# A change to a kernel

A Trainium2 kernel in Tile. Each change is traced through the code before it is run; then its result is given, and at the end why.

## The inputs

From the reference program:

~~~python
D_MODEL = 1024
BATCH = 1
SEQ = 128
DEPTH = 2
DEC_BATCH = 1
DEC_SEQ = 512
PAST_LEN = 128
GRID_W = 64
ROPE_BASE = 10000.0
EPS = 1e-6
NEG_INF = -1e30
Q_BLOCK = 128
N_BRANCH = 4
BRANCH_W = 256
A_HEADS = 4
A_KV_HEADS = 2
A_GROUP = A_HEADS // A_KV_HEADS
A_HD = 64
A_WINDOW = 128
A_SCALE = A_HD ** -0.5
B_HEADS = 4
B_Q_RANK = 192
B_KV_RANK = 128
B_NOPE = 64
B_ROPE = 32
B_VD = 64
B_SCALE = (B_NOPE + B_ROPE) ** -0.5
C_GROUPS = 4
C_GW = 64
C_WINDOWS = (2, 4, 8, 16)
D_HEADS = 4
D_DK = 64
D_DV = 64
D_CONV = 5
D_CHUNK = 64
FF_RAW = -(-8 * D_MODEL // 3)
D_FF = -(-FF_RAW // 256) * 256
IN_SIZES = (A_HEADS * A_HD, A_KV_HEADS * A_HD, A_KV_HEADS * A_HD,
            B_Q_RANK, B_KV_RANK, B_ROPE,
            C_GROUPS * C_GW,
            D_HEADS * (2 * D_DK + D_DV), D_HEADS * D_DV, 2 * D_HEADS, 2 * D_HEADS,
            N_BRANCH * D_MODEL)
P_IN = sum(IN_SIZES)
kernel_name = 'hybrid_prefix_diffusion_step'
~~~

The reference program's inputs, by name, type and shape:

~~~text
x_prompt: float32 [1, 128, 1024]
x_sample: float32 [1, 512, 1024]
cache_a_k: float32 [1, 2, 128, 2, 64]
cache_a_v: float32 [1, 2, 128, 2, 64]
cache_b_ckv: float32 [1, 2, 128, 128]
cache_b_krope: float32 [1, 2, 128, 32]
state_d_fwd: float32 [1, 2, 4, 64, 64]
state_d_bwd: float32 [1, 2, 4, 64, 64]
c: float32 [1, 1024]
c_ctx: float32 [1024]
w_mod: float32 [2, 1024, 6144]
b_mod: float32 [2, 6144]
g_pre1: float32 [2, 1024]
g_post1: float32 [2, 1024]
g_pre2: float32 [2, 1024]
g_post2: float32 [2, 1024]
w_in: float32 [2, 1024, 6256]
a_sink: float32 [2, 4]
b_g_cq: float32 [2, 192]
b_g_ckv: float32 [2, 128]
b_w_uq: float32 [2, 192, 384]
b_w_ukv: float32 [2, 128, 512]
c_w_pool: float32 [2, 4, 64, 64]
c_scale: float32 [2, 256]
d_conv: float32 [2, 5, 768]
d_a_log: float32 [2, 2, 4]
d_dt_bias: float32 [2, 2, 4]
d_g_norm: float32 [2, 64]
w_br: float32 [2, 4, 256, 1024]
w_o: float32 [2, 1024, 1024]
w_up: float32 [2, 1024, 5632]
w_down: float32 [2, 2816, 1024]
~~~

## The kernel

This version passes the check below. Parts that the changes do not touch are left out, as marked.

~~~python
from itertools import chain
import numpy as np
import concourse.bass as bass
import concourse.tile as tile
from concourse import mybir
F32 = mybir.dt.float32
F32R = mybir.dt.float32r
I32 = mybir.dt.int32
AF = mybir.ActivationFunctionType
ALU = mybir.AluOpType
AX = mybir.AxisListType
PSUM = mybir.MemoryType.PSUM if hasattr(mybir, "MemoryType") else bass.MemoryType.PSUM
D = 1024
KT = 8
NS = 512
NTOK = 640
NT = 5
DEPTH = 2
HV = ((0, 320), (320, 320))
D_FF = 2816
FT = D_FF // 128
FGROUPS = ((0, 8), (8, 15), (15, 22))
BQ, BKV = 192, 128
EPS = 1e-6
A_SC = 64 ** -0.5
B_SC = 96 ** -0.5
C_AQ, C_AK, C_TM, C_CIN, C_QKV, C_Z, C_AB, C_GATE = 0, 256, 384, 864, 1120, 1888, 2144, 2160
NEG = -1e30
BLK = 32
MSTR = 129 * 128
SLOT = 1280
TG = 648
PRI = 4000
BG = 3
CONV_POOL = ()
O_ID, O_LE, O_GE = 0, 128, 256
O_LVL = 384
O_ONE = O_LVL + 128
CW = O_ONE + 128
O_GT, O_LT = CW, CW + 128
O_AM = CW + 256
O_PA, O_PB = O_AM + 256, O_AM + 384
CALL = O_PB + 32
RS_S1 = -2.0 ** (-1 / 3)
RS_S0 = -(3 / 8 * 2.0 ** (-1 / 3)) ** 0.2
RS_F = RS_S0 ** 2, RS_S1 ** 2
RS_SEED = 1597463007.0 - 2.0 ** 31 + float(np.log2(-RS_S0)) * 2.0 ** 23
def host_constants():
# ... lines 49 to 72 left out
    for dim, o in ((64, 0), (32, 2)):
# ... lines 74 to 78 left out
        if dim == 64:
            rope[:, 0], rope[:, 1] = np.tile(cs, (2, 1)), np.tile(sn, (2, 1))
# ... lines 81 to 87 left out
            rc[(gi % 2) * 64:(gi % 2) * 64 + 64, gi // 2, o:o + T] = (np.float32(1) / (hi - lo).astype(np.float32))
    return c, rope, rc
def bc(ap, axis, n):
    a = ap.unsqueeze(axis)
    shape = list(a.shape)
    shape[axis] = n
    return a.to_broadcast(shape)
class Step:
    def __init__(self, nc, tc, pools, I, O):
        self.nc, self.tc, self.I, self.O = nc, tc, I, O
        self.sb, self.psp, self.dr = pools
        self.n = 0
        self.dma = nc.sync
        self.bg = None
    def name(self, s):
        self.n += 1
        return f"{s}_{self.n}"
    BUFS = dict(raw=2, whi=3, wlo=3, acc=4, tg=2, cv=2, oh=4, X=2, T=2, U=4, V=2, P=2, dt=2, st=4)
    PSB = dict(g=3, s=2, c=1, t=1, o=1)
    def t(self, tag, shape, dt=F32, bufs=None):
        n = self.name(tag)
        return self.sb.tile(list(shape), dt, name=n, tag=tag, bufs=bufs or self.BUFS.get(tag, 1))
    def ps(self, tag):
        return self.psp.tile([128, 512], F32, name=self.name("ps" + tag), tag="ps" + tag, bufs=self.PSB[tag])
    def mm(self, out, lhsT, rhs, start=True, stop=True):
        self.nc.tensor.matmul(out, lhsT, rhs, start=start, stop=stop, skip_group_check=True)
    def tr(self, out, in_):
        k = in_.shape[0]
        base = in_.base_partition() if hasattr(in_, "base_partition") else 0
        self.nc.tensor.transpose(out, in_, self.ident[base:base + k, base:base + k])
    def wchunk(self, parts, a, b, tags=("whi", "wlo")):
        nc = self.nc
        raw = self.t("raw", [128, 1024])
        rv = raw[:, :a * b].rearrange("p (a b) -> p a b", b=b)
        for sl, src in parts:
            self.dma.dma_start(rv[:, :, sl], src)
        hi, lo = (self.t(t, [128, 1024 if t[0] == "w" else SLOT], F32R)[:, :a * b] for t in tags)
        nc.scalar.activation(hi, raw[:, :a * b], AF.Copy)
        nc.vector.tensor_tensor(lo, raw[:, :a * b], hi, op=ALU.subtract)
        return hi.rearrange("p (a b) -> p a b", b=b), lo.rearrange("p (a b) -> p a b", b=b)
    def wchunk1(self, src):
        nc = self.nc
        raw = self.t("raw", [128, 1024])[:, :512]
        self.dma.dma_start(raw, src.rearrange("p k c -> p (k c)"))
        w = self.t("oh", [128, SLOT], F32R)[:, :1024].rearrange("p (a c) -> p a c", a=2)
        nc.scalar.activation(w[:, 0, :], raw, AF.Copy)
        nc.vector.tensor_tensor(w[:, 1, :], raw, w[:, 0, :], op=ALU.subtract)
        return w[:, 0:1, :], w[:, 1:2, :]
    def split(self, hi, lo, src, scale=None):
        nc = self.nc
        if scale is None:
            nc.scalar.activation(hi, src, AF.Copy)
            nc.vector.tensor_tensor(lo, src, hi, op=ALU.subtract)
        else:
            nc.scalar.activation(hi, src, AF.Copy, scale=scale)
            nc.vector.scalar_tensor_tensor(lo, src, scale, hi, op0=ALU.mult, op1=ALU.subtract)
    def fm(self, outs, w, h, nk, halves=(0, 1)):
        (whi, wlo), (hhi, hlo) = w, h
        for hf in halves:
            out, (o, sz) = outs[hf], HV[hf]
            for k in range(nk):
                for y, (wt, ht) in enumerate(((whi, hhi), (whi, hlo), (wlo, hhi))):
                    self.mm(out, wt(k), ht(k)[:, o:o + sz], k == 0 and y == 0, k == nk - 1 and y == 2)
    def fm_h(self, wch, hh, bank="g", outs=None, halves=(0, 1)):
        whi, wlo = wch
        if outs is None:
            outs = [self.ps(bank)[:, :320] for _ in HV]
        self.fm(outs, (lambda k: whi[:, k, :], lambda k: wlo[:, k, :]),
                (lambda k: hh[0][:, k, :], lambda k: hh[1][:, k, :]), KT, halves)
        return outs
    def tmm(self, out, w, kws, hs, khs, tok, first, last):
        whi, wlo = w
        hhi, hlo = hs
        n = len(kws)
        for x, (kw, kh) in enumerate(zip(kws, khs)):
            a, b = hhi(kh)[:, tok * 128:tok * 128 + 128], hlo(kh)[:, tok * 128:tok * 128 + 128]
            for y, (l, r) in enumerate(((a, whi[:, kw, :]), (a, wlo[:, kw, :]), (b, whi[:, kw, :]))):
                self.mm(out, l, r, first and x == 0 and y == 0, last and x == n - 1 and y == 2)
    def follow(self, ins, prev):
        self.tc.add_manual_dep(ins.ins, prev.ins.name,
                               mybir.DependencyInfo(mybir.DependencyClass.Sync, mybir.DependencyReason.DATA),
                               reason="order")
    def rsqrt(self, dst, ss, scale, eps=EPS):
        nc = self.nc
        sh = list(dst.shape)
# ... lines 173 to 175 left out
        def square():
            if sh[1:] == [1]:
                nc.vector.tensor_scalar(u, y, y, v, op0=ALU.mult, op1=ALU.mult)
            else:
                nc.vector.tensor_tensor(u, y, y, op=ALU.mult)
                nc.vector.tensor_tensor(u, u, v, op=ALU.mult)
        nc.vector.tensor_scalar(v, ss, scale, eps, op0=ALU.mult, op1=ALU.add)
        nc.vector.tensor_scalar(y.bitcast(I32), v.bitcast(I32), -0.5, RS_SEED, op0=ALU.mult, op1=ALU.add)
        square()
# ... lines 185 to 203 left out
    def mod_begin(self, l):
        I = self.I
        M = dict(l=l, ga=self.dr.tile([2, 2, 1024], F32, name=self.name("ga")))
        M["gp"] = self.t("gp", [128, 2, KT], bufs=2)
        for w, n in enumerate(("g_pre1", "g_pre2")):
            self.dma.dma_start(M["gp"][:, w, :], I[n][l].rearrange("(k p) -> p k", p=128))
        M["A"] = self.t("modA", [128, 2, 2, KT], bufs=2)
        M["B"] = self.t("modB", [128, 2, 2, KT], bufs=2)
        return M
    def mod_bias(self, l, g):
        row = self.t("cv", [128, TG])[:, :512]
        for j in range(4):
            self.dma.dma_start(row[32 * j:32 * j + 32, :],
                               self.I["b_mod"][l, g * 2048 + j * 512:g * 2048 + j * 512 + 512].partition_broadcast(32))
        return row
    def mod_group(self, M, g, bank, tr_tag, tags=("raw",)):
        nc, I, l = self.nc, self.I, M["l"]
        pb = self.ps(bank)
        row = self.mod_bias(l, g) if g == 0 else None
        n = 0
        for k in range(KT):
            for hf in range(2):
                tg = tags[n % len(tags)]
                n += 1
                raw = self.t(tg, [128, 1024 if tg == "raw" else SLOT])[:, :1024]
# ... lines 229 to 237 left out
        yield
    def mod_group_v(self, M, g, bank, tr_tag):
        nc, I, l = self.nc, self.I, M["l"]
        pb = self.ps(bank)
        for j in range(4):
            acc = self.t("P", [128, SLOT])[:, :1024].rearrange("p (s c) -> p s c", s=2)
# ... lines 244 to 260 left out
    def mod_finish(self, M, g, pb, row, tr_tag):
# ... lines 262 to 268 left out
        for kind, which, j0 in ops:
# ... lines 270 to 278 left out
        if g:
# ... lines 280 to 286 left out
            for jj in range(2):
                self.dma.dma_start(M["ga"][g - 1, :, jj * 512:jj * 512 + 512], gr[32 * (j0 + jj):32 * (j0 + jj) + 2, :])
    def prenorm(self, i, x, M, which, hh):
        nc = self.nc
        s = 0 if i < 4 else 1
        xn = self.t("P", [128, SLOT])[:, :1024]
        ss = self.t("ss", [128, 1], bufs=4)
        r = self.t("rr", [128, 1], bufs=4)
        nc.scalar.activation(xn, x, AF.Square, accum_out=ss)
        self.rsqrt(r, ss, 1.0 / D)
        nc.scalar.activation(xn, x, AF.Copy, scale=r)
        tps = [self.ps("t"), self.ps("c")]
        h32 = xn.rearrange("p (k t) -> p k t", k=KT)
        for k in range(KT):
            self.tr(tps[k // 4][:, (k % 4) * 128:(k % 4) * 128 + 128], h32[:, k, :])
        sl = slice(i * 128, i * 128 + 128)
        for q in range(2):
            for k in range(4 * q, 4 * q + 4):
                a, b = M["A"][:, which, s, k:k + 1], M["B"][:, which, s, k:k + 1]
                tp = tps[q][:, (k % 4) * 128:(k % 4) * 128 + 128]
                if k % 2:
                    nc.scalar.activation(h32[:, k, :], tp, AF.Identity, bias=b, scale=a)
                else:
                    nc.vector.tensor_scalar(h32[:, k, :], tp, a, b, op0=ALU.mult, op1=ALU.add)
            ks = slice(4 * q, 4 * q + 4)
            nc.scalar.activation(hh[0][:, ks, sl], h32[:, ks], AF.Copy)
            eng = nc.gpsimd if q == 0 else nc.vector
            eng.tensor_tensor(hh[1][:, ks, sl], h32[:, ks], hh[0][:, ks, sl], op=ALU.subtract)
    def first_norm(self, x_in, hh, mod, M):
        nc = self.nc
        xt = [self.t("X", [128, 2 * SLOT]).rearrange("p (k t) -> p k t", k=4) for _ in range(2)]
        for i in range(NT):
            x = self.x_load(x_in, i)
            xn = self.t("P", [128, SLOT])[:, :1024]
            ss = self.t("ss", [128, 1], bufs=4)
            r = self.t("rr", [128, 1], bufs=4)
            nc.scalar.activation(xn, x, AF.Square, accum_out=ss)
            self.rsqrt(r, ss, 1.0 / D)
            nc.scalar.activation(xn, x, AF.Copy, scale=r)
            tps = [self.ps("t"), self.ps("c")]
            for k in range(KT):
                self.tr(tps[k // 4][:, (k % 4) * 128:(k % 4) * 128 + 128], xn[:, k * 128:k * 128 + 128])
            for q, cp in enumerate((nc.scalar.copy, nc.vector.tensor_copy)):
                cp(xt[q][:, :, i * 128:i * 128 + 128], tps[q].rearrange("p (k t) -> p k t", k=4))
            for _ in range(3):
                next(mod, None)
        for _ in mod:
            pass
        pre = [self.tm_chunk(0, c) for c in range(2)]
        for k in range(KT):
            v = xt[k // 4][:, k % 4, :]
# ... lines 338 to 342 left out
            eng.tensor_tensor(hh[1][:, k, :], v, hh[0][:, k, :], op=ALU.subtract)
        return pre
    def new_h(self):
        return self.t("hhi", [128, KT, NTOK], F32R), self.t("hlo", [128, KT, NTOK], F32R)
    def load_G(self, M, which):
        out = []
        for s in range(2):
            g = self.t("oh", [128, SLOT])[:, :1024]
            self.dma.dma_start(g, M["ga"][which, s].partition_broadcast(128))
            out.append(g)
        return out
    def layer_consts(self, l):
        nc, I, dma = self.nc, self.I, self.dma
        L = {}
# ... lines 357 to 381 left out
        L["taps"] = taps
        return L
    def w_in(self, l, c0, n):
        return self.I["w_in"][l][:, c0:c0 + n].rearrange("(k p) c -> p k c", p=128)
    def tm_chunk(self, l, c):
        ks = slice(2 * c, 2 * c + 2)
        return self.wchunk([(slice(0, 480), self.w_in(l, C_TM, 480)[:, ks, :]),
                            (slice(480, 496), self.w_in(l, C_AB, 16)[:, ks, :])], 2, 496)
    def proj_tm(self, l, hh, pre):
        tmx = self.t("X", [128, 2 * SLOT])
        hs = (lambda k: hh[0][:, k, :], lambda k: hh[1][:, k, :])
        ps = [self.ps(t) for t in "gggss"]
        for c in range(4):
            ch = pre[c] if c < len(pre) else self.tm_chunk(l, c)
            for i in range(NT):
                self.tmm(ps[i][:, :496], ch, (0, 1), hs, (2 * c, 2 * c + 1), i, c == 0, c == 3)
        out = []
        for i in range(NT):
            t = tmx[:, i * 496:i * 496 + 496]
            self.nc.scalar.copy(t, ps[i][:, :496])
            out.append(t)
        ab = tmx[:, :NT * 496].rearrange("p (i c) -> p i c", c=496)[:, :, 480:496]
        return out, ab
    def fm_tile(self, l, hh, c0):
        ch = self.wchunk([(slice(0, 128), self.w_in(l, c0, 128))], KT, 128)
        r = self.fm_h(ch, hh)
        if self.bg:
            for _ in range(BG):
                next(self.bg, None)
        return r
    def mixer_c(self, l, hh, L):
        nc = self.nc
        W = 680
        rc = self.t("V", [128, SLOT])[:, :1280].rearrange("p (a t) -> p a t", a=2)
        self.dma.dma_start(rc, self.I["rcnt"])
        hi = self.t("oh", [128, SLOT], F32R)[:, :1280].rearrange("p (a t) -> p a t", a=2)
        lo = self.t("oh", [128, SLOT], F32R)[:, :1280].rearrange("p (a t) -> p a t", a=2)
        for a in range(2):
            ps = self.fm_tile(l, hh, C_CIN + a * 128)
            x = self.t("T", [128, SLOT])
            wp = x[:, 704:832]
            nc.gpsimd.memset(wp, 0.0)
            for g in range(2):
                self.dma.dma_start(wp[64 * g:64 * g + 64, 64 * g:64 * g + 64], self.I["c_w_pool"][l, 2 * a + g])
            for s, n in ((0, 8), (520, 16), (664, 16)):
                nc.gpsimd.memset(x[:, s:s + n], 0.0)
            nc.scalar.copy(x[:, 8:328], ps[0])
            nc.scalar.copy(x[:, 328:520], ps[1][:, :192])
            nc.scalar.copy(x[:, 536:664], ps[1][:, 192:320])
            r = self.t("P", [128, SLOT])
            nc.vector.memset(r[:, 664:680], 0.0)
            n1 = 679
            nc.vector.tensor_tensor(r[:, :n1], x[:, :n1], x[:, 1:n1 + 1], op=ALU.add)
            if a == 0:
                steps = ((64, 128, 2),)
            else:
                steps = ((0, 128, 2), (0, 128, 4), (64, 128, 8))
            for p0, p1, d in steps:
                n1 = 680 - 2 * d
                nc.vector.tensor_tensor(r[p0:p1, :n1], r[p0:p1, :n1], r[p0:p1, d:n1 + d], op=ALU.add)
            y = self.t("P", [128, SLOT])
            for g in range(2):
                w = (2, 4, 8, 16)[2 * a + g]
                sl = slice(64 * g, 64 * g + 64)
                for o, b, n in ((0, 8, NS), (NS, 536, 128)):
                    nc.vector.tensor_tensor(y[sl, o:o + n], r[sl, b - w // 2:b - w // 2 + n], rc[sl, a, o:o + n], op=ALU.mult)
            for o, b, n in ((0, 8, NS), (NS, 536, 128)):
                nc.vector.tensor_tensor(y[:, o:o + n], y[:, o:o + n], x[:, b:b + n], op=ALU.subtract)
            for o, n in HV:
                p = self.ps("t")[:, :320]
                self.mm(p, wp, y[:, o:o + n])
                nc.scalar.activation(hi[:, a, o:o + n], p, AF.Copy, scale=L["csc"][:, a:a + 1])
                nc.vector.scalar_tensor_tensor(lo[:, a, o:o + n], p, L["csc"][:, a:a + 1], hi[:, a, o:o + n],
                                               op0=ALU.mult, op1=ALU.subtract)
        return hi, lo
    def mixer_a(self, l, hh, L, tm):
        nc, I, O = self.nc, self.I, self.O
        q = self.t("T", [128, SLOT]).rearrange("p (g t) -> p g t", g=2)
        sl1 = self.t("T", [128, SLOT])
        qr = sl1[:, :1024].rearrange("p (g t) -> p g t", g=2)
        ck, cvt = sl1[:, 1024:1152], sl1[:, 1152:1280]
        sl2 = self.t("U", [128, SLOT])
# ... lines 464 to 468 left out
        for g in range(2):
            ch = self.wchunk([(slice(0, 64), wq[:, :, g * 64:g * 64 + 64]),
                              (slice(64, 128), wq[:, :, 128 + g * 64:192 + g * 64])], KT, 128)
            ps = self.fm_h(ch, hh)
            for p, (o, n) in zip(ps, HV):
                nc.scalar.copy(q[:, g, o:o + n], p)
        ps = self.fm_tile(l, hh, C_AK)
        for p, (o, n) in zip(ps, HV):
            nc.scalar.copy(k[:, o:o + n], p)
        self.dma.dma_start(ckt, I["cache_a_k"][0, l].rearrange("t h d -> t (h d)"))
        self.dma.dma_start(cvt, I["cache_a_v"][0, l].rearrange("t h d -> t (h d)"))
# ... lines 480 to 497 left out
        for i in range(NT):
            if i < 4:
                kb = [j for j in (i - 1, i + 1, i) if 0 <= j < 4]
                nb = len(kb) + 1
            else:
                kb, nb = [4], 1
            W = nb * 128
            qs = slice(i * 128, i * 128 + 128)
            for h in range(4):
# ... lines 507 to 529 left out
                for c in range(nb):
                    self.tr(tp[:, c * 128:c * 128 + 128], pt[:, c * 128:c * 128 + 128])
                nc.scalar.copy(pT[:, :W], tp[:, :W])
                vs = slice(64 * (h // 2), 64 * (h // 2) + 64)
                if h % 2 == 0:
                    opv = self.ps("o")
                po = opv[64 * (h % 2):64 * (h % 2) + 64, 0:128]
                for c in range(nb):
                    v = cvt[:, vs] if (i < 4 and c == nb - 1) else tm[kb[c]][:, vs]
                    self.mm(po, v, pT[:, c * 128:c * 128 + 128], c == 0, c == nb - 1)
                if h % 2:
                    ov = opv[:, 0:128]
                    nc.scalar.copy(hi[:, h // 2, qs], ov)
                    self.a_done = nc.vector.tensor_tensor(lo[:, h // 2, qs], ov, hi[:, h // 2, qs], op=ALU.subtract)
        return hi, lo
    def mixer_b(self, l, L, tm):
        nc, I, O = self.nc, self.I, self.O
        ss = self.t("b_ss", [128, NT, 2])
        rr = self.t("b_rr", [128, NT, 2])
        for i in range(NT):
# ... lines 550 to 586 left out
        R = slice(64, 96)
# ... lines 588 to 602 left out
        def rope(dst, src):
            p = self.ps("t")
            self.mm(p[R, :], permB[R, :], src)
            tmp = self.t("dt", [128, 512])
            nc.vector.tensor_tensor(tmp[R, :NS], p[R, :], rpt[R, 1, :], op=ALU.mult)
            nc.gpsimd.tensor_tensor(dst, src, rpt[R, 0, :], op=ALU.mult)
            nc.vector.tensor_tensor(dst, dst, tmp[R, :NS], op=ALU.add)
# ... lines 610 to 618 left out
        for h in range(4):
# ... lines 620 to 630 left out
            for o, n in ((0, 512), (512, 256)):
                p = self.ps("s")
                self.mm(p[0:64, :n], wukv[:, h * 128:h * 128 + 64], ckvT[:, o:o + n])
                self.follow(nc.scalar.copy(kc[0:64, o:o + n], p[0:64, :n]), self.a_done)
            self.follow(nc.gpsimd.tensor_copy(kc[R, :], krc[R, :768]), self.a_done)
            ob, oc = 64 * (h % 2), h // 2
# ... lines 637 to 641 left out
            for i in range(NT):
# ... lines 643 to 667 left out
                for c in range(min(4, W // 128)):
                    self.tr(tp[:, c * 128:c * 128 + 128], pt[:, c * 128:c * 128 + 128])
                nc.scalar.copy(pT[:, :min(W, 512)], tp[:, :min(W, 512)])
                if W > 512:
                    self.tr(po[:, 128:256], pt[:, 512:640])
                    nc.vector.tensor_copy(pT[:, 512:640], po[:, 128:256])
                for c, j in enumerate(vl):
                    self.mm(po[o2, :128], vb[:, j, vs], pT[:, c * 128:c * 128 + 128], c == 0, c == len(vl) - 1)
                nc.scalar.copy(hi[o2, oc, qs], po[o2, :128])
                nc.vector.tensor_tensor(lo[o2, oc, qs], po[o2, :128], hi[o2, oc, qs], op=ALU.subtract)
        return hi, lo
    def gdn_scalars(self, L, ab):
        nc = self.nc
        G = {}
# ... lines 682 to 717 left out
            nc.scalar.activation(kg[:, :, d * 4:d * 4 + 4], pv[:, 2 + d], AF.Exp)
        nc.scalar.activation(el, pv[:, 4], AF.Exp)
        nc.vector.tensor_tensor(kg, kg, be, op=ALU.mult)
        return dict(be=be, g2=g2.bitcast(F32), eg=eg, kg=kg, el=el)
    def proj_d(self, l, hh, L):
        nc = self.nc
        for pr in range(2):
            for w in range(3):
                ps = self.fm_tile(l, hh, C_QKV + w * 256 + pr * 128)
                x = self.t("tg", [128, TG])
                for s, n in ((0, 2), (514, 2), (644, 4)):
                    nc.gpsimd.memset(x[:, s:s + n], 0.0)
                nc.scalar.copy(x[:, 2:322], ps[0])
                nc.scalar.copy(x[:, 322:514], ps[1][:, :192])
                nc.scalar.copy(x[:, 516:644], ps[1][:, 192:320])
                a = self.t("cv", [128, TG])
                tp = L["taps"][:, w * 2 + pr, :]
                eng = nc.gpsimd if w in CONV_POOL else nc.vector
                eng.tensor_scalar(a[:, :642], x[:, 0:642], tp[:, 0:1], None, op0=ALU.mult)
                for j in range(1, 5):
                    eng.scalar_tensor_tensor(a[:, :642], x[:, j:j + 642], tp[:, j:j + 1], a[:, :642], op0=ALU.mult, op1=ALU.add)
                nc.scalar.activation(x[:, 0:642], a[:, :642], AF.Tanh, scale=0.5)
                nc.vector.scalar_tensor_tensor(a[:, :642], x[:, 0:642], 1.0, a[:, :642], op0=ALU.add, op1=ALU.mult)
                self.dma.dma_start(self.xd[l, pr, w, :, 0:512], a[:, 0:512])
                self.dma.dma_start(self.xd[l, pr, w, :, 512:640], a[:, 514:642])
        for pr in range(2):
            ps = self.fm_tile(l, hh, C_Z + pr * 128)
            sz = self.t("tg", [128, TG])
            for p, (o, n) in zip(ps, HV):
                nc.scalar.activation(sz[:, o:o + n], p, AF.Tanh, scale=0.5)
                nc.vector.scalar_tensor_tensor(sz[:, o:o + n], sz[:, o:o + n], 1.0, p, op0=ALU.add, op1=ALU.mult)
            self.dma.dma_start(self.xd[l, pr, 3], sz[:, 0:640])
    def mixer_d(self, l, L, G, pr, hi, lo):
        nc, I, O = self.nc, self.I, self.O
        v4 = lambda t: t.rearrange("p i (h c) -> p i h c", h=2)
        qk = self.t("V", [128, SLOT]).rearrange("p (a i c) -> p a i c", a=2, c=128)
        vv = self.t("V", [128, SLOT])[:, :640].rearrange("p (i c) -> p i c", c=128)
        qh_, kh_ = qk[:, 0], qk[:, 1]
        for w, dst in enumerate((qh_, kh_, vv)):
# ... lines 757 to 764 left out
            if w < 2:
                sq = self.t("P", [128, SLOT])[:, :640].rearrange("p (i c) -> p i c", c=128)
                nc.scalar.activation(sq, dst, AF.Square)
                ss = self.t("d_ss", [128, 10], bufs=2)
                rr = self.t("d_rr", [128, 10], bufs=2)
                nc.vector.tensor_reduce(ss, sq.rearrange("p i (h c) -> p (i h) c", c=64), axis=AX.X, op=ALU.add)
                self.rsqrt(rr, ss, 0.25)
                nc.vector.tensor_scalar(rr, rr, 0.5 * 64 ** -0.5 if w == 0 else 0.5, None, op0=ALU.mult)
                xv = dst.rearrange("p i (h c) -> p (i h) c", c=64)
# ... lines 774 to 776 left out
        XT = Xm.rearrange("p d (i h) c -> p d h i c", h=2)
        aT = self.t("X", [128, 2 * SLOT]).rearrange("p (d h i c) -> p d h i c", d=2, h=2, c=128)
        for i in range(NT):
# ... lines 780 to 783 left out
            eD, mb, kq = w[:, 0:512], w[:, 512:1024], w[:, 1024:1280]
            nc.scalar.copy(kq, p[:, :256])
            dp = self.ps("o")
            for d in range(2):
# ... lines 788 to 808 left out
        U, tmp = (x.rearrange("p (r c) -> p r c", c=BLK) for x in (pb, pt))
        blocks = lambda z: (z.rearrange("(b q) -> b q", q=BLK * 129)[:, :BLK * 128]
                            .rearrange("b (r c) -> b r c", c=128)[:, :, 0:BLK])
        P = slice(0, 40), slice(64, 104)
# ... lines 813 to 840 left out
        for d in range(2):
            tt = self.t("TU"[d], [128, SLOT])
            TT = tt.rearrange("p (m c) -> p m c", c=128)
            T = self.t("TU"[d], [128, SLOT]).rearrange("p (m c) -> p m c", c=128)
# ... lines 845 to 856 left out
                p = self.ps("to"[d])[:, :n * 128].rearrange("p (m c) -> p m c", c=128)
# ... lines 858 to 870 left out
                p = self.ps("to"[d])[:, :n * 64].rearrange("p (m c) -> p m c", c=64)
# ... lines 872 to 879 left out
            for i in range(NT):
# ... lines 881 to 885 left out
                self.tr(p[:, 256:384], kq[:, i, 128:256])
                nc.scalar.copy(uw[:, i, :], p[:, 0:256])
                nc.vector.tensor_copy(kq[:, i, 128:256], p[:, 256:384])
        seen = set()
        St = [None, None]
        H = slice(0, 64), slice(64, 128)
        for n in range(NT):
            for d in range(2):
# ... lines 894 to 901 left out
                S = St[d]
                pc = self.ps("c" if d == 0 else "o")
                vp = self.t("vp", [128, 128], bufs=2)
                if S is not None:
                    self.mm(pc[:, 0:128], uw[:, i, 128:256], S)
                    nc.vector.tensor_tensor(vp, uw[:, i, 0:128], pc[:, 0:128], op=ALU.subtract)
# ... lines 908 to 912 left out
                for h in range(2):
                    new = pc[H[h], 128 + 64 * h:192 + 64 * h]
                    if S is not None:
                        nc.vector.scalar_tensor_tensor(S2[H[h], H[h]], S[H[h], H[h]],
                                                       G["el"][H[h], i, d * 2 + pr:d * 2 + pr + 1], new,
                                                       op0=ALU.mult, op1=ALU.add)
                    else:
                        nc.vector.tensor_copy(S2[H[h], H[h]], new)
                if S is not None:
                    self.mm(pc[:, 256:384], kq[:, i, 128:256], S, True, False)
                for h in range(2):
                    self.mm(pc[:, 256 + 64 * h:320 + 64 * h], aT[:, d, h, i, :], vp[:, H[h]], S is None, True)
                if i not in seen:
                    nc.scalar.copy(ob[:, i, :], pc[:, 256:384])
                else:
                    nc.vector.tensor_tensor(ob[:, i, :], ob[:, i, :], pc[:, 256:384], op=ALU.add)
                seen.add(i)
                St[d] = S2
                if n == 0:
                    for h in range(2):
                        self.dma.dma_start(O["new_state_d_fwd" if d == 0 else "new_state_d_bwd"][0, l, 2 * pr + h],
                                           S2[H[h], H[h]])
        sz = self.t("cv", [128, TG])
        self.dma.dma_start(sz[:, 0:640], self.xd[l, pr, 3])
        sq = self.t("P", [128, SLOT])[:, :640]
        of = ob.rearrange("p i c -> p (i c)")
        nc.scalar.activation(sq, of, AF.Square)
        ss = self.t("o_ss", [128, 10], bufs=2)
        rr = self.t("o_rr", [128, 10], bufs=2)
        nc.vector.tensor_reduce(ss, sq.rearrange("p (n c) -> p n c", c=64), axis=AX.X, op=ALU.add)
        self.rsqrt(rr, ss, 1.0 / 64)
        ov = of.rearrange("p (n c) -> p n c", c=64)
        nc.vector.tensor_tensor(ov, ov, bc(rr, 2, 64), op=ALU.mult)
        p, p1 = self.ps("t"), self.ps("o")
        for i in range(NT):
            self.tr(p[:, i * 128:i * 128 + 128] if i < 4 else p1[:, 0:128], ob[:, i, :])
        nc.vector.scalar_tensor_tensor(sz[:, 0:512], p, L["gn"], sz[:, 0:512], op0=ALU.mult, op1=ALU.mult)
        nc.vector.scalar_tensor_tensor(sz[:, 512:640], p1[:, 0:128], L["gn"], sz[:, 512:640], op0=ALU.mult, op1=ALU.mult)
        self.split(hi[:, pr, :], lo[:, pr, :], sz[:, 0:640])
    def gate(self, l, hh, m, n):
        gp = self.fm_tile(l, hh, C_GATE + m * D + n * 128)
        tg = self.t("tg", [128, TG])[:, :NTOK]
        for p, (o, sz) in zip(gp, HV):
            self.nc.scalar.activation(tg[:, o:o + sz], p, AF.Tanh, scale=0.5)
        return tg
    def gates_ahead(self, l, hh, m):
        for n in range(KT):
            self.dma.dma_start(self.gd[l, n], self.gate(l, hh, m, n))
    def gates(self, l, hh, m, br, acc, first, mix, ahead=False):
        nc = self.nc
        wb = {}
        for n in range(KT):
            if n % 4 == 0:
                wb = self.wchunk([(slice(0, 512), self.I["w_br"][l, m][:, n * 128:n * 128 + 512]
                                   .rearrange("(k p) c -> p k c", p=128))], 2, 512)
            if ahead:
                tg = self.t("tg", [128, TG])[:, :NTOK]
                self.dma.dma_start(tg, self.gd[l, n])
            else:
                tg = self.gate(l, hh, m, n)
            bp = [self.ps("g")[:, :320] for _ in HV]
            cs = slice((n % 4) * 128, (n % 4) * 128 + 128)
            self.fm(bp, (lambda k: wb[0][:, k, cs], lambda k: wb[1][:, k, cs]),
                    (lambda k: br[0][:, k, :], lambda k: br[1][:, k, :]), 2)
            a = acc[n // 2][:, n % 2, :]
            for p, (o, sz) in zip(bp, HV):
                dst = a if first else tg
                nc.vector.scalar_tensor_tensor(dst[:, o:o + sz], tg[:, o:o + sz], 1.0, p, op0=ALU.add, op1=ALU.mult)
            if not first:
                nc.gpsimd.tensor_tensor(a, a, tg, op=ALU.add)
            if mix is not None:
                mh, ml = mix[n]
                self.split(mh, ml, a, 0.5)
    def x_load(self, src, i):
        x = self.t("V", [128, SLOT])[:, :1024]
        self.dma.dma_start(x, src(i))
        return x
    def out_proj(self, l, mix, M, xsrc, xdst, hh2):
        nc = self.nc
        G = self.load_G(M, 0)
        hs = (lambda k: mix[k][0], lambda k: mix[k][1])
        w = self.I["w_o"][l].rearrange("(k p) c -> p k c", p=128)
        ps = [self.ps(t) for t in "gggss"]
        for c in range(4):
            ch = self.wchunk([(slice(0, 512), w[:, 2 * c:2 * c + 2, 0:512])], 2, 512)
            for i in range(NT):
                self.tmm(ps[i], ch, (0, 1), hs, (2 * c, 2 * c + 1), i, c == 0, c == 3)
        t0, ss = [], []
        for i in range(NT):
            if i % 2 == 0:
                tt = self.t("acc", [128, SLOT])
            t = tt[:, (i % 2) * 512:(i % 2) * 512 + 512]
            nc.scalar.copy(t, ps[i])
            s = self.t("o_s2", [128, 2], bufs=6)
            j = self.t("tg", [128, TG])[:, :NTOK]
            nc.scalar.activation(j[:, :512], t, AF.Square, accum_out=s[:, 0:1])
            t0.append(t)
            ss.append(s)
        chs = [self.wchunk([(slice(0, 512), w[:, 2 * c:2 * c + 2, 512:1024])], 2, 512,
                           ("whi", "wlo") if c < 3 else ("oh", "oh")) for c in range(4)]
        for i in range(NT):
            p = self.ps("g")
            for c in range(4):
                self.tmm(p, chs[c], (0, 1), hs, (2 * c, 2 * c + 1), i, c == 0, c == 3)
            x = self.post(i, t0[i], p, ss[i], G, xsrc, xdst, M, 1, hh2)
        head = self.ffn_head(l, hh2)
        self.prenorm(4, x, M, 1, hh2)
        return head
    def post(self, i, t0, t1, s, G, xsrc, xdst, M, which, hh2):
        nc = self.nc
        x = self.x_load(xsrc, i)
        g = G[0 if i < 4 else 1]
        j = self.t("tg", [128, TG])[:, :NTOK]
        nc.scalar.activation(j[:, :512], t1, AF.Square, accum_out=s[:, 1:2])
        r = self.t("rr", [128, 1], bufs=4)
        sa = self.t("ss", [128, 1], bufs=4)
        nc.vector.tensor_tensor(sa, s[:, 0:1], s[:, 1:2], op=ALU.add)
        self.rsqrt(r, sa, 1.0 / D)
        nc.vector.scalar_tensor_tensor(t0, t0, r, g[:, 0:512], op0=ALU.mult, op1=ALU.mult)
        nc.vector.scalar_tensor_tensor(j[:, :512], t1, r, g[:, 512:1024], op0=ALU.mult, op1=ALU.mult)
        nc.gpsimd.tensor_tensor(x[:, 0:512], x[:, 0:512], t0, op=ALU.add)
        nc.vector.tensor_tensor(x[:, 512:1024], x[:, 512:1024], j[:, :512], op=ALU.add)
        self.dma.dma_start(xdst(i), x)
        if hh2 is not None and i < 4:
            self.prenorm(i, x, M, which, hh2)
        return x
    def up_chunk(self, l, c0):
        return self.wchunk([(slice(0, 128), self.I["w_up"][l][:, c0:c0 + 128].rearrange("(k p) c -> p k c", p=128))], KT, 128)
    def ffn_head(self, l, hh):
        head = {}
        for n, up in ((0, 0), (0, 1), (1, 0)):
            ch = self.up_chunk(l, up * D_FF + n * 128)
            p = self.ps("s" if up else "g")[:, :320]
            self.fm_h(ch, hh, outs=[p, None], halves=(0,))
            head[n, up] = ch, p
        return head
    def ffn(self, l, hh, head, M, Mn, xsrc, xdst, hh2, filler):
        step = lambda: next(filler, None) if filler is not None else None
        nc, I = self.nc, self.I
        wd = I["w_down"][l].rearrange("(k p) c -> p k c", p=128)
        ys = []
        G = None
        for gi, (f0, f1) in enumerate(FGROUPS):
            nf = f1 - f0
            parts = {}
            for nm in ("hi", "lo"):
                if nm == "hi":
                    tl = [self.t("X", [128, 2 * SLOT], F32R)[:, :2560].rearrange("p (a t) -> p a t", a=4) for _ in range(2)]
                else:
                    tl = [self.t(tg, [128, SLOT], F32R)[:, :1280].rearrange("p (a t) -> p a t", a=2)
                          for tg in ("T", "T", "U", "U")]
                per = 4 if nm == "hi" else 2
                parts[nm] = [tl[n // per][:, n % per, :] for n in range(nf)]
            for n in range(nf):
                gu = []
                for up in range(2):
                    bank = "s" if up else "g"
                    if gi == 0 and (n, up) in head:
                        ch, p = head[n, up]
                        outs = [p, self.ps(bank)[:, :320]]
                        self.fm_h(ch, hh, outs=outs, halves=(1,))
                    else:
                        outs = self.fm_h(self.up_chunk(l, up * D_FF + (f0 + n) * 128), hh, bank)
                    gu.append(outs)
                    step()
                gp, up = gu
                s = self.t("tg", [128, TG])[:, :NTOK]
                for p, (o, sz) in zip(gp, HV):
                    nc.scalar.activation(s[:, o:o + sz], p, AF.Silu)
                for p, (o, sz) in zip(up, HV):
                    nc.vector.tensor_tensor(s[:, o:o + sz], s[:, o:o + sz], p, op=ALU.mult)
                self.split(parts["hi"][n], parts["lo"][n], s)
            hs = (lambda k: parts["hi"][k], lambda k: parts["lo"][k])
            kc = [(k, min(k + 2, nf)) for k in range(0, nf, 2)]
            last = gi == len(FGROUPS) - 1
            for half in range(2):
                co = half * 512
                mk = lambda a, b: self.wchunk([(slice(0, 512), wd[:, f0 + a:f0 + b, co:co + 512])], b - a, 512)
                if gi == 0 and half == 0:
                    for i in range(NT):
                        if i < 4:
                            ys.append(self.t("acc", [128, SLOT])[:, :1024])
                        else:
                            ys.append(self.t("oh", [128, SLOT])[:, :1024])
                if last and half == 1:
                    G = self.load_G(M, 1)
                    chs = [mk(a, b) if b - a == 2 else self.wchunk1(wd[:, f0 + a:f0 + b, co:co + 512]) for a, b in kc]
                    for i in range(NT):
                        p = self.ps("g")
                        for ci, (a, b) in enumerate(kc):
                            self.tmm(p, chs[ci], range(b - a), hs, range(a, b), i, ci == 0, ci == len(kc) - 1)
                        y = ys[i]
                        nc.vector.tensor_tensor(y[:, 512:], y[:, 512:], p, op=ALU.add)
                        x = self.post(i, y[:, :512], y[:, 512:], self.ffs[i], G, xsrc, xdst, Mn, 0, hh2)
                    if hh2 is not None:
                        self.prenorm(4, x, Mn, 0, hh2)
                else:
                    ps = [self.ps(b) for b in ("ssctg" if half == 0 else "ggssc")]
                    for ci, (a, b) in enumerate(kc):
                        ch = mk(a, b)
                        step()
                        for i in range(NT):
                            self.tmm(ps[i], ch, range(b - a), hs, range(a, b), i, ci == 0, ci == len(kc) - 1)
                    for i in range(NT):
                        y = ys[i][:, co:co + 512]
                        if gi == 0:
                            nc.scalar.copy(y, ps[i])
                        else:
                            nc.vector.tensor_tensor(y, y, ps[i], op=ALU.add)
                    if last:
                        self.ffs = []
                        for i in range(NT):
                            s = self.t("o_s2", [128, 2], bufs=6)
                            j = self.t("tg", [128, TG])[:, :NTOK]
                            nc.scalar.activation(j[:, :512], ys[i][:, :512], AF.Square, accum_out=s[:, 0:1])
                            self.ffs.append(s)
    def run(self):
        nc, I, O, tc = self.nc, self.I, self.O, self.tc
# ... lines 1131 to 1137 left out
        xs = self.dr.tile([2, NTOK, D], F32, name="xs")
        n = 10 * MSTR
        self.z1 = [self.dr.tile([n], F32, name=f"z1_{d}") for d in range(2)]
        self.z2 = [[self.dr.tile([n], F32, name=f"z2_{d}_{w}") for w in range(2)] for d in range(2)]
        self.xd = self.dr.tile([DEPTH, 2, 4, 128, NTOK], F32, name="xd")
        self.gd = self.dr.tile([DEPTH, KT, 128, NTOK], F32, name="gd")
        M = self.mod_begin(0)
        mod0 = self.mod_group(M, 0, "o", "s", ("T", "U", "U"))
        def x_in(i):
            return I["x_sample"][0, i * 128:i * 128 + 128] if i < 4 else I["x_prompt"][0]
        def y_out(i):
            return O["y_sample"][0, i * 128:i * 128 + 128] if i < 4 else O["y_prompt"][0]
        def x_mid(w):
            return lambda i: xs[w, i * 128:i * 128 + 128]
        hh = self.new_h()
        pre = self.first_norm(x_in, hh, mod0, M)
        self.dma.dma_start(cst[:, O_LE:CW], I["cst"][:, O_LE:CW])
        raw = self.t("cv", [128, TG])[:, :256]
        self.dma.dma_start(raw, I["cst"][:, O_GT:O_GT + 256])
        tri = self.t("tri", [128, 256], F32R)
        nc.scalar.copy(tri, raw)
        self.tri = tri[:, 0:128], tri[:, 128:256]
        self.cGT, self.cLT = (x.bitcast(F32) for x in self.tri)
        zt = self.t("X", [128, 2 * SLOT])
        nc.gpsimd.memset(zt, 0.0)
        for d in range(2):
            for w in range(2):
                self.dma.dma_start(self.z2[d][w].rearrange("(p q) -> p q", p=128), zt[:, :n // 128])
        xsrc = x_in
        for l in range(DEPTH):
            tm, ab = self.proj_tm(l, hh, pre if l == 0 else [])
            L = self.layer_consts(l)
            G = self.gdn_scalars(L, ab)
# ... lines 1171 to 1195 left out
            hh = self.new_h()
            head = self.out_proj(l, mix, M, xsrc, x_mid(0), hh)
            Mn = None
            filler = None
            if l + 1 < DEPTH:
                Mn = self.mod_begin(l + 1)
                filler = chain(*(self.mod_group_v(Mn, g, "o", "t") for g in range(3)))
            nh = self.new_h() if l + 1 < DEPTH else None
            dst = x_mid(1) if l + 1 < DEPTH else y_out
            self.ffn(l, hh, head, M, Mn, x_mid(0), dst, nh, filler)
            xsrc, hh, M = x_mid(1), nh, Mn
_INS = ["x_prompt", "x_sample", "cache_a_k", "cache_a_v", "cache_b_ckv", "cache_b_krope", "state_d_fwd", "state_d_bwd",
# ... lines 1208 to 1210 left out
_OUTS = [("y_prompt", (1, 128, 1024)), ("y_sample", (1, 512, 1024)), ("new_cache_a_k", (1, 2, 128, 2, 64)),
# ... lines 1212 to 1214 left out
def kernel(**inputs):
# ... lines 1216 to 1223 left out
    for name, a in arrays.items():
        I[name[3:]] = nc.dram_tensor(name, a.shape, mybir.dt.from_np(a.dtype), kind="ExternalInput").ap()
    for name, shape in _OUTS:
        O[name] = nc.dram_tensor(f"out_{name}", shape, F32, kind="ExternalOutput").ap()
    with tile.TileContext(nc) as tc:
        with tc.tile_pool(name="sb", bufs=1) as sb, \
                tc.tile_pool(name="ps", bufs=1, space=bass.MemoryType.PSUM) as psp, \
                tc.tile_pool(name="dr", bufs=1, space=bass.MemoryType.DRAM) as dr:
# ... lines 1232 to 1235 left out
~~~

## The check

Each version is built for the chip and then run in the instruction-level simulator with its race detector on. The run must end, and the outputs must be finite and agree with the reference within bounds. A version can fail by a data race, a semaphore race, a deadlock, NaN or inf, wrong values, a read of memory that it has not written, or a refusal by the build. The simulator fills memory that was never written with NaN and refuses most reads of bytes that still belong to an earlier tile. Tile gives a tile its slot at its first write; tiles of one tag take their slots in the order in which the code first writes them, while other ready work may be reordered; a deadlock over slots is found when the kernel is built. The race detector takes semaphore waits and drains, with what follows from them, as order. Queue order serves between TensorE's matmuls and transposes, except in the row-tile case below; on another engine it does not order a compute instruction's write after an earlier compute instruction's read, whatever the distance. It also counts as data races, when nothing orders them, two engines on one PSUM bank and 32-partition quadrant, reads included; two matmuls from different row tiles of one tiling mode into one bank and quadrant; and two Pool instructions in which different Q7 cores both read or both write the same 16 partitions, the cores being counted from each operand's start partition. A wait on an engine's compute instruction covers its earlier compute instructions. Most reads of SBUF or PSUM bytes last written under another tensor's name are refused, padding included.

## Change 1, to the kernel above

~~~diff
--- before.py
+++ after.py
@@ -16,7 +16,7 @@
 NTOK = 640
 NT = 5
 DEPTH = 2
-HV = ((0, 320), (320, 320))
+HV = ((0, 384), (384, 256))
 D_FF = 2816
 FT = D_FF // 128
 FGROUPS = ((0, 8), (8, 15), (15, 22))
@@ -97,6 +97,7 @@
         self.nc, self.tc, self.I, self.O = nc, tc, I, O
         self.sb, self.psp, self.dr = pools
         self.n = 0
+        self.late = []
         self.dma = nc.sync
         self.bg = None
     def name(self, s):
@@ -151,7 +152,7 @@
     def fm_h(self, wch, hh, bank="g", outs=None, halves=(0, 1)):
         whi, wlo = wch
         if outs is None:
-            outs = [self.ps(bank)[:, :320] for _ in HV]
+            outs = [self.ps(bank)[:, :n] for _, n in HV]
         self.fm(outs, (lambda k: whi[:, k, :], lambda k: wlo[:, k, :]),
                 (lambda k: hh[0][:, k, :], lambda k: hh[1][:, k, :]), KT, halves)
         return outs
@@ -394,6 +395,8 @@
         for c in range(4):
             ch = pre[c] if c < len(pre) else self.tm_chunk(l, c)
             for i in range(NT):
+                if i == 3 and self.late:
+                    self.late.pop(0)()
                 self.tmm(ps[i][:, :496], ch, (0, 1), hs, (2 * c, 2 * c + 1), i, c == 0, c == 3)
         out = []
         for i in range(NT):
@@ -425,9 +428,9 @@
                 self.dma.dma_start(wp[64 * g:64 * g + 64, 64 * g:64 * g + 64], self.I["c_w_pool"][l, 2 * a + g])
             for s, n in ((0, 8), (520, 16), (664, 16)):
                 nc.gpsimd.memset(x[:, s:s + n], 0.0)
-            nc.scalar.copy(x[:, 8:328], ps[0])
-            nc.scalar.copy(x[:, 328:520], ps[1][:, :192])
-            nc.scalar.copy(x[:, 536:664], ps[1][:, 192:320])
+            nc.scalar.copy(x[:, 8:392], ps[0])
+            nc.scalar.copy(x[:, 392:520], ps[1][:, :128])
+            nc.scalar.copy(x[:, 536:664], ps[1][:, 128:256])
             r = self.t("P", [128, SLOT])
             nc.vector.memset(r[:, 664:680], 0.0)
             n1 = 679
@@ -448,7 +451,7 @@
             for o, b, n in ((0, 8, NS), (NS, 536, 128)):
                 nc.vector.tensor_tensor(y[:, o:o + n], y[:, o:o + n], x[:, b:b + n], op=ALU.subtract)
             for o, n in HV:
-                p = self.ps("t")[:, :320]
+                p = self.ps("t")[:, :n]
                 self.mm(p, wp, y[:, o:o + n])
                 nc.scalar.activation(hi[:, a, o:o + n], p, AF.Copy, scale=L["csc"][:, a:a + 1])
                 nc.vector.scalar_tensor_tensor(lo[:, a, o:o + n], p, L["csc"][:, a:a + 1], hi[:, a, o:o + n],
@@ -727,9 +730,9 @@
                 x = self.t("tg", [128, TG])
                 for s, n in ((0, 2), (514, 2), (644, 4)):
                     nc.gpsimd.memset(x[:, s:s + n], 0.0)
-                nc.scalar.copy(x[:, 2:322], ps[0])
-                nc.scalar.copy(x[:, 322:514], ps[1][:, :192])
-                nc.scalar.copy(x[:, 516:644], ps[1][:, 192:320])
+                nc.scalar.copy(x[:, 2:386], ps[0])
+                nc.scalar.copy(x[:, 386:514], ps[1][:, :128])
+                nc.scalar.copy(x[:, 516:644], ps[1][:, 128:256])
                 a = self.t("cv", [128, TG])
                 tp = L["taps"][:, w * 2 + pr, :]
                 eng = nc.gpsimd if w in CONV_POOL else nc.vector
@@ -970,7 +973,7 @@
                 self.dma.dma_start(tg, self.gd[l, n])
             else:
                 tg = self.gate(l, hh, m, n)
-            bp = [self.ps("g")[:, :320] for _ in HV]
+            bp = [self.ps("g")[:, :sz] for _, sz in HV]
             cs = slice((n % 4) * 128, (n % 4) * 128 + 128)
             self.fm(bp, (lambda k: wb[0][:, k, cs], lambda k: wb[1][:, k, cs]),
                     (lambda k: br[0][:, k, :], lambda k: br[1][:, k, :]), 2)
@@ -1014,10 +1017,8 @@
             p = self.ps("g")
             for c in range(4):
                 self.tmm(p, chs[c], (0, 1), hs, (2 * c, 2 * c + 1), i, c == 0, c == 3)
-            x = self.post(i, t0[i], p, ss[i], G, xsrc, xdst, M, 1, hh2)
-        head = self.ffn_head(l, hh2)
-        self.prenorm(4, x, M, 1, hh2)
-        return head
+            self.post(i, t0[i], p, ss[i], G, xsrc, xdst, M, 1, hh2)
+        return self.ffn_head(l, hh2)
     def post(self, i, t0, t1, s, G, xsrc, xdst, M, which, hh2):
         nc = self.nc
         x = self.x_load(xsrc, i)
@@ -1033,18 +1034,23 @@
         nc.gpsimd.tensor_tensor(x[:, 0:512], x[:, 0:512], t0, op=ALU.add)
         nc.vector.tensor_tensor(x[:, 512:1024], x[:, 512:1024], j[:, :512], op=ALU.add)
         self.dma.dma_start(xdst(i), x)
-        if hh2 is not None and i < 4:
-            self.prenorm(i, x, M, which, hh2)
-        return x
+        if hh2 is not None:
+            norm = lambda: self.prenorm(i, x, M, which, hh2)
+            if i < 3:
+                norm()
+            else:
+                self.late.append(norm)
     def up_chunk(self, l, c0):
         return self.wchunk([(slice(0, 128), self.I["w_up"][l][:, c0:c0 + 128].rearrange("(k p) c -> p k c", p=128))], KT, 128)
     def ffn_head(self, l, hh):
         head = {}
         for n, up in ((0, 0), (0, 1), (1, 0)):
             ch = self.up_chunk(l, up * D_FF + n * 128)
-            p = self.ps("s" if up else "g")[:, :320]
+            p = self.ps("s" if up else "g")[:, :HV[0][1]]
             self.fm_h(ch, hh, outs=[p, None], halves=(0,))
             head[n, up] = ch, p
+            if self.late:
+                self.late.pop(0)()
         return head
     def ffn(self, l, hh, head, M, Mn, xsrc, xdst, hh2, filler):
         step = lambda: next(filler, None) if filler is not None else None
@@ -1069,7 +1075,7 @@
                     bank = "s" if up else "g"
                     if gi == 0 and (n, up) in head:
                         ch, p = head[n, up]
-                        outs = [p, self.ps(bank)[:, :320]]
+                        outs = [p, self.ps(bank)[:, :HV[1][1]]]
                         self.fm_h(ch, hh, outs=outs, halves=(1,))
                     else:
                         outs = self.fm_h(self.up_chunk(l, up * D_FF + (f0 + n) * 128), hh, bank)
@@ -1103,9 +1109,7 @@
                             self.tmm(p, chs[ci], range(b - a), hs, range(a, b), i, ci == 0, ci == len(kc) - 1)
                         y = ys[i]
                         nc.vector.tensor_tensor(y[:, 512:], y[:, 512:], p, op=ALU.add)
-                        x = self.post(i, y[:, :512], y[:, 512:], self.ffs[i], G, xsrc, xdst, Mn, 0, hh2)
-                    if hh2 is not None:
-                        self.prenorm(4, x, Mn, 0, hh2)
+                        self.post(i, y[:, :512], y[:, 512:], self.ffs[i], G, xsrc, xdst, Mn, 0, hh2)
                 else:
                     ps = [self.ps(b) for b in ("ssctg" if half == 0 else "ggssc")]
                     for ci, (a, b) in enumerate(kc):
~~~

### Trace

1. The hunks, in order.
- `HV` becomes (0,384),(384,256): half 0 is token tiles 0 to 2, half 1 is tiles 3 and 4.
- `self.late = []`: a Python list of deferred calls.
- `fm_h`: PSUM views are `:n` wide, 384 and 256.
- `proj_tm`: one deferred call is popped at `i == 3` of each `c` trip. This touches `hhi`/`hlo`, `P`, `pst`, `psc`.
- `mixer_c`: three copy ranges into `x`, and the `pst` view becomes `:n`.
- `proj_d`: three copy ranges into the `tg` tile.
- `gates`: `bp` widths.
- `out_proj`: the final `prenorm(4, ...)` is removed.
- `post`: tiles 0 to 2 are normed at once, tiles 3 and 4 are appended to `late`. The closure holds `x` (tag `V`, 2 slots).
- `ffn_head`: view `:384`, one pop per trip.
- `ffn`: view `:256`, and the final `prenorm(4, ...)` is removed.

2. Widths. 384 fp32 columns are 1536 bytes and 256 are 1024 bytes, both inside the [128, 512] tile of `ps`. The halves sum to 640 = `NTOK`. `fm` takes `ht(k)[:, o:o + sz]` from `HV[hf]`, so each output and moving operand agree in width.

3. `mixer_c` copies. `ps[0]` holds tokens 0 to 383 and goes to columns 8:392. `ps[1][:, :128]` holds tokens 384 to 511 and goes to 392:520. `ps[1][:, 128:256]` holds tokens 512 to 639 and goes to 536:664. The memsets cover 0:8, 520:536 and 664:680, so 0:680 is written without a gap. The pool matmul reads `y[:, 0:384]` and `y[:, 384:640]`, both written by the `(0, 8, NS), (NS, 536, 128)` loops.

4. `proj_d` copies. The ranges are 2:386 (384 wide), 386:514 (128) and 516:644 (128). The memsets cover 0:2, 514:516 and 644:648. The last tap reads `x[:, 4:646]`, all of it written. The loops in `gate`, `mixer_a` and the `sz` part run on `zip(ps, HV)` and follow the new widths; `bp` in `gates` matches `tg[:, o:o + sz]`.

5. The closure. `norm` binds `i`, `x`, `M`, `which`, `hh2` of one call of `post`, so each deferred call carries its own tile number. `post` appends tile 3, then tile 4, and `pop(0)` returns them in that order. In the last layer's `ffn`, `hh2` is None and nothing is appended.

6. `out_proj` into `ffn_head`. Question: does a matmul read `hh2` columns before their norm is traced?
- Trip (0,0): `halves=(0,)` reads columns 0:384, written by the immediate norms of tiles 0, 1, 2. The pop then writes `sl` = 384:512.
- Trip (0,1): reads 0:384; the pop writes 512:640.
- Trip (1,0): `late` is empty.
The first read of 384:640 is `halves=(1,)` in `ffn`, traced after both pops. That ordering closes the question for this path.

7. Slots on that path. `V` holds `x` of tiles 3 and 4; `x_load` for tile 3 needs tile 1's slot and for tile 4 tile 2's slot, both released by immediate norms. `ffn_head` takes no `V` tile. The head holds two `psg` and one `pss`, while `prenorm` takes `pst` and `psc`, which are other tags. The three `whi`/`wlo` chunks fill the three slots, as three `up_chunk` calls did before the change. The deferred norms find their banks free here.

8. `ffn` of layer 0 into `proj_tm` of layer 1. In `run`, `nh = self.new_h()` makes fresh `hhi`/`hlo` tiles of shape [128, 8, 640], and `ffn` passes them as `hh2`. In the `last and half == 1` branch `post` norms tiles 0, 1, 2, writing columns 0:384, and leaves `late` = [tile 3, tile 4]. `hh` becomes `nh`, and the first line of the layer loop is `self.proj_tm(l, hh, [])`. No call between them touches `late`.

9. The `proj_tm` loop by hand, l = 1.
- c = 0, i = 0, 1, 2: `tmm` reads `hhi(kh)[:, tok * 128:tok * 128 + 128]` for kh = 0, 1, columns 0:384, all written.
- c = 0, i = 3: `if i == 3 and self.late:` pops one call, `prenorm(3, ...)`, which writes `hh[0][:, ks, 384:512]` and `hh[1]` alike. `tmm` then reads 384:512, written just before.
- c = 0, i = 4: the condition `i == 3` is false, so no pop. `tmm` reads `hh[0][:, 0, 512:640]`, `hh[1][:, 0, 512:640]` and the same for k = 1. `late` still holds tile 4.
- c = 1, i = 3: the second pop runs `prenorm(4, ...)`, which writes 512:640 for all eight k.
- c = 1, i = 4, and c = 2, 3: reads of k = 2 to 7 come after that write.

10. Question: who writes `nh[:, 0:2, 512:640]` under its own name before the read at c = 0, i = 4? The only writers of `hh2` in the printed lines are the last two instructions of each `q` trip in `prenorm`, limited to `sl = slice(i * 128, i * 128 + 128)`. The removed line `self.prenorm(4, x, Mn, 0, hh2)` was that writer. In program order the read now precedes the write, so the tracked dependency places the write of tile 4 after the read. `hhi` and `hlo` have one slot each (they are absent from `BUFS`), so those bytes were last written by the `ffn_head` pop of step 6 under the previous tile's name, for instance an earlier `hhi_n`. The check refuses most reads of bytes last written under another tensor's name. The six matmuls of that `tmm` call read such bytes as their stationary operand.

11. Question: does a slot deadlock at build time come first? `proj_tm` holds "gggss", five banks. The popped norms need `pst` and `psc`; `psc` was last used by the norm of tile 2, and `pst` by that norm or by the filler, whose inner lines are left out. The filler is stepped 2 × 22 times in the up loops and more in the down loops. `P` has two slots and each norm releases its own. `x` of tiles 3 and 4 stay in both `V` slots until c = 1, and the printed lines of `proj_tm` take no `V` tile. `prenorm(4)`'s writes into `hh` wait for the c = 0, i = 4 matmuls, which wait on weights of chunk 0 and on a `pss` slot, not on tile 4's norm. The waits form a chain with an end, not a cycle.

12. Layer 0's `proj_tm` runs with `late` empty, since no `post` has run before it; `first_norm` writes whole rows `hh[1][:, k, :]`, its lines for `hh[0]` are left out.

13. Weighing. Widths, copy ranges and the `ffn_head` path close on their own lines. One fault is certain on every schedule: `proj_tm` pops once per `c` trip, two calls are pending, and the c = 0, i = 4 matmul of layer 1 reads columns 512:640 of the new `hhi`/`hlo` before `prenorm(4)` writes them. Were the read let through, tile 4's projection would use FFN-norm values of layer 0 for k = 0, 1 and give wrong prompt outputs, but the refusal of another tile's bytes is met earlier. The forecast is a failure on a read of memory that still holds another tile's data.

Verdict before the run: it reads memory that it has not written, or goes out of bounds (chance of passing: 3 in 100).

### Result

The version read memory that it had not written, or went out of bounds.

~~~text
RuntimeError: Attempt to read data for sbuf tensor hhi_1264_7668 (id: 760) accessed memory that's potentially conflicting with
  - hhi_1132_6957 (line 110, 
~~~

## Trying a fix

Steps 9 and 10 already found this: the reader, `hhi_1264_7668` (id 760), fits layer 0's `nh`, and `hhi_1132_6957`, the conflicting tensor, fits the earlier tile in the one `hhi` slot. The message is cut after "line 110,". The repair must pop tile 4 before its first `tmm`.

~~~diff
--- before.py
+++ after.py
@@ -396,5 +396,5 @@
             ch = pre[c] if c < len(pre) else self.tm_chunk(l, c)
             for i in range(NT):
-                if i == 3 and self.late:
+                if i >= 3 and self.late:
                     self.late.pop(0)()
                 self.tmm(ps[i][:, :496], ch, (0, 1), hs, (2 * c, 2 * c + 1), i, c == 0, c == 3)
~~~

In layer 1 at `c == 0`, `i == 3` pops the norm of tile 3 and `i == 4` that of tile 4, so columns 384:512 and 512:640 are each written before their `tmm`. Later trips find `late` empty, and `ffn_head` already pops twice before its columns are read. The norms use `pst` and `psc` beside the five banks of `gggss`, one each, eight in all. A slot cycle through left-out filler lines or a fault hidden behind the refused read remains possible, but is unlikely. Chance of passing: 88 in 100.

The patched version passed the check.

The run confirms that both norms now precede the reads of their columns; the patched version was not run on a chip. The patch cures the fault and keeps both norms deferred. It gives up work between the pops: only tile 3's six matmuls of chunk 0 remain there. By the code, holding back tile 4's chunk 0 `tmm` until after the second pop at `c == 1`, and before its chunk 1 `tmm`, would also mend it. "eight in all" is wrong for `proj_tm`: `gggss`, `pst` and `psc` make seven; `pso` is the eighth.

## Why change 1 failed

The check, as stated on this page, refuses most reads of bytes last written under another tensor's name, this matmul's read among them, and `hhi` has one slot. Before the change, `self.prenorm(4, x, Mn, 0, hh2)` at the end of `ffn` wrote columns 512:640 before `proj_tm` read them; after it, the `c == 0`, `i == 4` call reads them before the second pop.

The code settles the chip (not run): tile 4's write is ordered after this read, so two of the eight k terms of the prompt tile's projection would use layer 0's FFN norm.

The trace in hindsight. The forecast was right; steps 9 and 10 decided it. Step 11 is false in one clause: only tile 4's `x` stays in its `V` slot until c = 1, since tile 3's norm is popped at c = 0, i = 3. The failing version built and ran to this read, so no slot deadlock came first; that step rested partly on left-out lines of `mod_group_v`. Step 12 rested on left-out lines of `first_norm`, and step 4's `mixer_a` check on partly printed code; the patched version keeps those lines and widths, and it passed. The trace named no second fault, and the run showed none.

To carry over. When writes are deferred into a queue and popped inside a later loop, count the pending calls against the pops that run before each slice is first read. Run the first trip by hand for every tile index.
